# A change to a kernel

A Trainium2 kernel in raw Bass for eight cores. Each change is traced through the code before it is run; then its result is given, and at the end why.

## The inputs

From the reference program:

~~~python
D_MODEL = 2048
BATCH = 1
SEQ = 512
DEPTH = 1
CHUNK = 64
ATTN_WINDOW = 128
WINDOW_CHUNKS = ATTN_WINDOW // CHUNK
HEAD_DIM = 64
N_Q_HEADS = D_MODEL // (2 * HEAD_DIM)
N_KV_HEADS = 2
Q_PER_KV = N_Q_HEADS // N_KV_HEADS
ATTN_WIDTH = N_Q_HEADS * HEAD_DIM
KV_WIDTH = N_KV_HEADS * HEAD_DIM
POOL_WINDOWS = (2, 4, 8, 16)
POOL_WIDTH = D_MODEL // 2
N_POOL_GROUPS = len(POOL_WINDOWS)
POOL_GROUP = POOL_WIDTH // N_POOL_GROUPS
IN_WIDTH = ATTN_WIDTH + 2 * KV_WIDTH + POOL_WIDTH + 2 * D_MODEL
PEER_HEADS = 8
N_KEYS = 128
N_EXPERTS = N_KEYS * N_KEYS
PEER_QUERY_DIM = 256
PEER_HALF = PEER_QUERY_DIM // 2
PEER_TOPK = 16
PEER_TOKEN_BLOCK = 128
N_MOD = 6
RMS_EPS = 1e-6
kernel_name = "chunk_causal_hybrid_swa_pool_peer_block"
_drawn_inputs = setup_inputs
def setup_inputs(seed: int = 0) -> dict:
    key = jax.random.key(seed)
    ks = jax.random.split(key, 20)
    f32 = jnp.float32
    L, D = DEPTH, D_MODEL
    def nrm(k, shape, scale):
        return jax.random.normal(k, shape, f32) * scale
    return {
        "x": nrm(ks[0], (BATCH, SEQ, D), 1.0),
        "c": nrm(ks[1], (BATCH, D), 1.0),
        "w_ada": nrm(ks[2], (L, D, N_MOD * D), 0.5 * D ** -0.5),
        "b_ada": nrm(ks[3], (L, N_MOD * D), 0.01),
        "norm1_g": 1.0 + nrm(ks[4], (L, D), 0.05),
        "w_in": nrm(ks[5], (L, D, IN_WIDTH), D ** -0.5),
        "q_norm_g": 1.0 + nrm(ks[6], (L, HEAD_DIM), 0.05),
        "k_norm_g": 1.0 + nrm(ks[7], (L, HEAD_DIM), 0.05),
        "attn_sinks": nrm(ks[8], (L, N_Q_HEADS), 1.0),
        "pool_group_w": nrm(ks[9], (L, N_POOL_GROUPS, POOL_GROUP, POOL_GROUP), POOL_GROUP ** -0.5),
        "pool_scale": 1.0 + nrm(ks[10], (L, POOL_WIDTH), 0.1),
        "w_branch_attn": nrm(ks[11], (L, ATTN_WIDTH, D), ATTN_WIDTH ** -0.5),
        "w_branch_pool": nrm(ks[12], (L, POOL_WIDTH, D), POOL_WIDTH ** -0.5),
        "w_out": nrm(ks[13], (L, D, D), D ** -0.5),
        "norm2_g": 1.0 + nrm(ks[14], (L, D), 0.05),
        "w_query": nrm(ks[15], (L, D, PEER_HEADS * PEER_QUERY_DIM), D ** -0.5),
        "sub_keys": nrm(ks[16], (L, PEER_HEADS, 2, N_KEYS, PEER_HALF), PEER_HALF ** -0.5),
        "expert_down": nrm(ks[17], (L, N_EXPERTS, D), D ** -0.5),
        "expert_up": nrm(ks[18], (L, N_EXPERTS, D), (PEER_HEADS * PEER_TOPK) ** -0.5),
    }
def setup_inputs(seed=0):
    import zlib
    import numpy as np
    out = dict(_drawn_inputs(seed))
    spreads = {}
    factors = {'b_ada': 8.0,
     'norm1_g': 6.721,
     'q_norm_g': 8.0,
     'k_norm_g': 8.0,
     'attn_sinks': 8.0,
     'pool_scale': 3.853,
     'norm2_g': 8.0,
     'w_query': 3.842,
     'sub_keys': 3.865,
     'expert_down': 4.283,
     'expert_up': 3.845}
    for name, (base, spread) in spreads.items():
        noise = np.random.default_rng([zlib.crc32(name.encode()), seed]).standard_normal(out[name].shape)
        drawn = base * np.exp(spread * noise) if base else spread * noise
        out[name] = __import__('jax').numpy.asarray(drawn.astype(out[name].dtype))
    for name, factor in factors.items():
        out[name] = (out[name] * factor).astype(out[name].dtype)
    return out
~~~

## The kernel

This version passes the check below. Parts that the changes do not touch are left out, as marked.

~~~python
from contextlib import ExitStack
import numpy as np
import concourse.bass as bass
from concourse import mybir
F32 = mybir.dt.float32
U32 = mybir.dt.uint32
ALU = mybir.AluOpType
ACT = mybir.ActivationFunctionType
AX = mybir.AxisListType
P = 128
CORES = 8
D = 2048
C = D // P
T = 64
HD = 64
NQ, NKV = 16, 2
NH = NQ // NKV
AW, PW = NQ * HD, D // 2
WINDOWS = (2, 4, 8, 16)
NG = len(WINDOWS)
PG = PW // NG
PH, NK, TOPK = 8, 128, 16
PICKS = PH * TOPK // 2
HALF = D // 2
BANK = 512
EPS = 1e-6
SCALE = HD ** -0.5
MASKED = -1.0e30
NEG = -3.0e38
TILE = 2048
GROUPS = [("shift1_0", 8), ("shift1_1", 8), ("scale1_0", 8), ("scale1_1", 8),
          ("kv", 2), ("q", 8), ("pool", 8), ("ga_0", 8), ("ga_1", 8), ("gp_0", 8), ("gp_1", 8),
          ("wba_0", 4), ("wba_1", 4), ("wbp_0", 4), ("wbp_1", 4),
          ("gate1_0", 8), ("gate1_1", 8), ("out_0", 8), ("out_1", 8),
          ("shift2_0", 8), ("shift2_1", 8), ("scale2_0", 8), ("scale2_1", 8),
          ("query_0", 8), ("query_1", 8), ("gate2_0", 8), ("gate2_1", 8)]
FIRST, END, COUNT = {}, {}, dict(GROUPS)
_n = 0
for _name, _tiles in GROUPS:
    FIRST[_name], END[_name] = _n, _n + _tiles
    _n += _tiles
N_TILES = _n
RING = 12
PER = 4
PICK_GROUPS = PICKS // PER
GATHERS = [("down", n) for n in range(PER)]
for _g in range(PICK_GROUPS):
    if _g + 1 < PICK_GROUPS:
        GATHERS += [("down", PER * (_g + 1) + n) for n in range(PER)]
    GATHERS += [("up", PER * _g + n) for n in range(PER)]
GATHERS[-1:] = [("up_half", 0), ("up_half", 1)]
FINAL = [(0, 0, BANK), (1, 0, BANK // 2), (1, BANK // 2, BANK)]
PLACE = {what: N_TILES + n for n, what in enumerate(GATHERS)}
VEC = [("c", C), ("b_shift1", C), ("b_scale1", C), ("b_shift2", C), ("b_scale2", C), ("g1", C), ("g2", C),
       ("pool_scale", PW // P), ("sinks", NH), ("q_g", HD), ("k_g", HD), ("mask", P), ("window", NG * T),
       ("ident", P), ("token", T), ("same_token", P), ("iota", TOPK), ("eps", 1)]
VCOL, _n = {}, 0
for _name, _w in VEC:
    VCOL[_name] = slice(_n, _n + _w)
    _n += _w
VEC_W = _n
def build(nc, stream, vec_in, gate_in, x_rows, pool_w, keys_t, down, up, out):
    ctx = ExitStack()
    with ctx:
        def sem(name):
            return ctx.enter_context(nc.semaphore(name))
        BASE, LIMIT, KB = 16512, 229368, 1024
        def at(name, shape, off, dt=F32):
            size = 4
            for n in shape[1:]:
                size *= n
            assert BASE + off + size <= LIMIT, (name, off, size)
            return nc.alloc_sbuf_tensor_at(name, shape, dt, offset=BASE + off)
        vec = at("vec", [P, VEC_W], 0)
        o = 4 * KB
        assert 4 * VEC_W <= o
        gate_rows = at("gate_rows", [2 * 4, 2 * BANK], o)
        small = at("small", [P, 640], o + 4 * KB)
        cond_rep = at("cond_rep", [P, C, T], o + 6 * KB + 512)
        mod_row = [at(f"mod_row{k}", [P, 2, BANK], o + (10 + 4 * k) * KB + 512) for k in range(2)]
        o += 18 * KB + 512
        h_t = at("h_t", [P, C, P], o)
        h2_t = at("h2_t", [P, C, P], o)
        x1 = at("x1", [P, HALF], o + 8 * KB)
        gate = at("gate", [P, 2, BANK], o + 12 * KB)
        merged = at("merged", [P, HALF], o + 16 * KB)
        xn2 = at("xn2", [P, HALF], o + 16 * KB)
        m_t = at("m_t", [P, HALF // P, P], o + 20 * KB)
        x2_t = at("x2_t", [P, HALF // P, P], o + 20 * KB)
        sq2 = at("sq2", [P, HALF], o + 20 * KB)
        keys = at("keys", [P, 2 * PH, NK], o + 24 * KB)
        o += 32 * KB
        xr = at("xr", [P, D], o)
        pool_wt = at("pool_wt", [P, NG, 2, PG], o + 8 * KB)
        qn = at("qn", [P, NH, HD], o + 16 * KB)
        q_sq = at("q_sq", [P, NH, HD], o + 18 * KB)
        q_t = at("q_t", [P, NH // 2, P], o + 20 * KB)
        sc = at("sc", [P, 2, NH // 2, P], o + 22 * KB)
        p_t = at("p_t", [P, NH, P], o + 26 * KB)
        zp = at("zp", [P, PW], o + 30 * KB)
        pooled_t = at("pooled_t", [P, PW // P, T], o + 34 * KB)
        y_t = at("y_t", [P, AW // P, T], o + 36 * KB)
        yp_t = at("yp_t", [P, PW // P, T], o + 38 * KB)
        ga = at("ga", [P, 2, BANK], o + 40 * KB)
        gp = at("gp", [P, 2, BANK], o + 44 * KB)
        k_sq = at("k_sq", [P, NKV, HD], o + 48 * KB)
        kn = at("kn", [P, NKV, HD], o + 48 * KB + 512)
        v_rows = at("v_rows", [P, NKV * HD], o + 49 * KB)
        k_dup = at("k_dup", [P, NKV, 2, HD], o + 49 * KB + 512)
        k_t = at("k_t", [P, NKV, P], o + 50 * KB + 512)
        h2_rows = at("h2_rows", [P, D], o)
        q_rows = [at(f"q_rows{b}", [P, BANK], o + (8 + 2 * b) * KB) for b in range(2)]
        qr_t = [at(f"qr_t{b}", [P, 4, P], o + (12 + 2 * b) * KB) for b in range(2)]
        s_all = [at(f"s_all{b}", [P, 4, NK], o + (16 + 2 * b) * KB) for b in range(2)]
        s_rest = at("s_rest", [P, 4, NK], o + 20 * KB)
        cand = at("cand", [P, 2, TOPK, TOPK], o + 22 * KB)
        cand_rest = at("cand_rest", [P, 2, TOPK, TOPK], o + 24 * KB)
        pick = at("pick", [P, 4, TOPK, TOPK], o + 26 * KB)
        picked = at("picked", [P, 4, TOPK, TOPK], o + 30 * KB)
        val = at("val", [P, 4, TOPK], o + 34 * KB)
        val_at = at("val_at", [P, 4, TOPK], o + 34 * KB + 256, U32)
        val_at_f = at("val_at_f", [P, 4, TOPK], o + 34 * KB + 512)
        pos = at("pos", [P, 2, TOPK], o + 34 * KB + 768, U32)
        pos_ab = at("pos_ab", [P, 2, 2, TOPK], o + 35 * KB, U32)
        pos_f = at("pos_f", [P, 2, 2, TOPK], o + 35 * KB + 256)
        key_ij = at("key_ij", [P, 2, 2, TOPK], o + 35 * KB + 512)
        expert_f = at("expert_f", [P, 2, TOPK], o + 35 * KB + 768)
        expert = at("expert", [P, PICKS], o + 36 * KB, U32)
        half_f = at("half_f", [P, 2], o + 37 * KB + 512)
        half_row = at("half_row", [P, 2], o + 37 * KB + 544, U32)
        top = at("top", [P, 4, TOPK], o + 36 * KB + 256)
        weight = at("weight", [P, 4, TOPK], o + 36 * KB + 512)
        dots = at("dots", [P, PICKS], o + 36 * KB + 768)
        gelus = at("gelus", [P, PICKS], o + 37 * KB)
        acts = at("acts", [P, PICKS], o + 37 * KB + 256)
        DIAGS = 3
        diag = [at(f"diag{d}", [P, PER, T], o + (38 + d) * KB) for d in range(DIAGS)]
        o += 51 * KB + 512
        slot = [at(f"slot{s}", [P, TILE], o + 8 * KB * s) for s in range(RING)]
        def v(name):
            return vec[:, VCOL[name]]
        cursor = [0]
        def vector(width):
            cursor[0] += width
            assert cursor[0] <= 640
            return small[:, cursor[0] - width:cursor[0]]
        cond, c_sig = vector(C), vector(C)
        ss1, root1, rstd1 = vector(1), vector(1), vector(1)
        shift = [vector(C), vector(C)]
        scale = [vector(C), vector(C)]
        mul = [vector(C), vector(C)]
        k_ss, k_root, k_rstd = vector(NKV), vector(NKV), vector(NKV)
        q_ss, q_root, q_rstd = vector(NH), vector(NH), vector(NH)
        s_max, s_top, sink_d, sink_e, s_sum, s_den, s_inv = (vector(NH) for _ in range(7))
        ss2, root2, rstd2 = vector(1), vector(1), vector(1)
        w_sum, w_inv = vector(4), vector(4)
        bank = [ctx.enter_context(nc.psum_tensor(f"bank{b}", [P, BANK], F32)) for b in range(8)]
        def blocks(b, n):
            return bank[b][:, :].rearrange("p (n t) -> p n t", n=n)
        ident = v("ident")
        vec_landed, gate_landed, x_landed = sem("vec_landed"), sem("gate_landed"), sem("x_landed")
        pool_w_landed, keys_landed = sem("pool_w_landed"), sem("keys_landed")
        x_taken, x1_loaded = sem("x_taken"), sem("x1_loaded")
        tile_landed = [sem(f"tile_landed{s}") for s in range(RING)]
        tile_used = sem("tile_used")
        c_sig_ready, cond_ready = sem("c_sig_ready"), sem("cond_ready")
        ss1_ready, root1_ready, xn_ready = sem("ss1_ready"), sem("root1_ready"), sem("xn_ready")
        xt_done, xt_copied = sem("xt_done"), sem("xt_copied")
        rows_copied, cols_done, cols_read = sem("rows_copied"), sem("cols_done"), sem("cols_read")
        mod_ready = sem("mod_ready")
        h_even, h_odd = sem("h_even"), sem("h_odd")
        k_sq_ready, v_ready, k_ss_ready, k_root_ready = (sem("k_sq_ready"), sem("v_ready"), sem("k_ss_ready"),
                                                         sem("k_root_ready"))
        k_read, k_ready = sem("k_read"), sem("k_ready")
        q_sq_ready, q_ss_ready, q_root_ready = sem("q_sq_ready"), sem("q_ss_ready"), sem("q_root_ready")
        q_read, q_ready = sem("q_read"), sem("q_ready")
# ... lines 177 to 195 left out
        sub_done, sub_copied = sem("sub_done"), sem("sub_copied")
        experts_ready, top_ready, top_exp = sem("experts_ready"), sem("top_ready"), sem("top_exp")
        row_landed = [sem(f"row_landed{s}") for s in range(RING)]
        dots_done, gelu_done, diag_ready, ups_done = (sem("dots_done"), sem("gelu_done"), sem("diag_ready"),
                                                      sem("ups_done"))
        half_ready, sum_done = sem("half_ready"), sem("sum_done")
        final_ready, out_stored = sem("final_ready"), sem("out_stored")
        dve_step = sem("dve_step")
        def block_of(cc):
            return cc // 8 * 4 + cc % 4, cc // 4 % 2
        def row_landing(q):
            s = q % RING
            return sum(1 for n in range(N_TILES, q + 1) if n % RING == s)
        with nc.Block() as block:
            @block.sync
            def _(sp):
                def tiles(a, b):
                    for n in range(a, b):
                        if n >= RING:
                            sp.wait_ge(tile_used, n - RING + 1)
                        sp.dma_start(slot[n % RING][:, :], stream[n]).then_inc(tile_landed[n % RING], 16)
                sp.dma_start(vec[:, :], vec_in).then_inc(vec_landed, 16)
                tiles(0, 2)
                sp.dma_start(xr[:, :], x_rows).then_inc(x_landed, 16)
                tiles(2, END["scale1_0"])
                sp.dma_start(pool_wt[:, :, :, :], pool_w).then_inc(pool_w_landed, 16)
                tiles(END["scale1_0"], END["wbp_1"])
                sp.dma_start(gate_rows[:, :], gate_in).then_inc(gate_landed, 16)
                tiles(END["wbp_1"], END["out_1"])
                sp.dma_start(keys[:, :, :], keys_t).then_inc(keys_landed, 16)
                tiles(END["out_1"], N_TILES)
                for n, (g, a, z) in enumerate(FINAL):
                    cols = slice(g * BANK + a, g * BANK + z)
                    sp.wait_ge(final_ready, n + 1)
                    sp.dma_start(out[:, cols], x1[:, cols]).then_inc(out_stored, 16)
                sp.wait_ge(out_stored, 16 * len(FINAL))
            @block.gpsimd
            def _(pool):
                for g, (kind, n) in enumerate(GATHERS):
                    q = N_TILES + g
                    if kind == "down" and n % (PICKS // 2) == 0:
                        pool.wait_ge(experts_ready, n // (PICKS // 2) + 1)
                    last = q - RING
                    if last < N_TILES:
                        pool.wait_ge(tile_used, last + 1)
                    elif GATHERS[last - N_TILES][0] == "down":
                        pool.wait_ge(dots_done, GATHERS[last - N_TILES][1] + 1)
                    else:
                        pool.wait_ge(ups_done, GATHERS[last - N_TILES][1] + 1)
                    if kind == "up_half":
                        pool.wait_ge(half_ready, 1)
                        pool.indirect_dma_start(
                            slot[q % RING][:, 0:HALF], None, up.rearrange("e (g n) -> (e g) n", g=2),
                            bass.IndirectOffsetOnAxis(ap=half_row[:, n:n + 1], axis=0))\
                            .then_inc(row_landed[q % RING], 16)
                    else:
                        pool.indirect_dma_start(
                            slot[q % RING][:, :], None, down if kind == "down" else up,
                            bass.IndirectOffsetOnAxis(ap=expert[:, n:n + 1], axis=0))\
                            .then_inc(row_landed[q % RING], 16)
            @block.tensor
            def _(pe):
                def product(name, b, lhs, t0=0, t1=None, opened=False):
                    count = COUNT[name]
                    for t in range(t0, count if t1 is None else t1):
                        n = FIRST[name] + t
                        pe.wait_ge(tile_landed[n % RING], 16 * (n // RING + 1))
                        w = slot[n % RING][:, :].rearrange("p (c h n) -> p c h n", c=2, h=2)
                        for c in range(2):
                            cc = 2 * t + c
                            for h in range(2):
                                mm = pe.matmul(bank[b][h * T:(h + 1) * T, :], lhs(cc), w[:, c, h, :],
                                               start=(cc == 0 and not opened), stop=(cc == 2 * count - 1))
                        mm.then_inc(tile_used, 1)
                def cond_lhs(cc):
                    return cond_rep[:, cc, :]
                def gate_bias(b, row):
                    for h in range(2):
                        r = row + h
                        pe.matmul(bank[b][h * T:(h + 1) * T, :],
                                  gate_rows[:, BANK + r * T:BANK + (r + 1) * T], gate_rows[:, 0:BANK],
                                  start=True, stop=False)
                def mod_columns(k, b0):
                    for g in range(2):
                        for n in range(4):
                            mm = pe.transpose(bank[b0 + g][:, n * P:(n + 1) * P],
                                              mod_row[k][:, g, n * P:(n + 1) * P], ident)
                    mm.then_inc(cols_done, 1)
# ... lines 284 to 286 left out
                for g in range(2):
                    for h in range(2):
                        mm = pe.matmul(bank[2 + g][h * T:(h + 1) * T, :], ident[:, T:2 * T],
                                       xr[:, g * HALF + h * BANK:g * HALF + (h + 1) * BANK], start=True, stop=True)
                    mm.then_inc(x_taken, 1)
                product("shift1_0", 0, cond_lhs, t0=4)
# ... lines 293 to 318 left out
                def h_own(cc):
                    return h_t[:, cc, T:2 * T]
# ... lines 321 to 409 left out
                def half_columns(t):
                    def lhs(cc):
                        n, h = block_of(cc)
                        return t[:, n, h * T:(h + 1) * T]
                    return lhs
# ... lines 415 to 438 left out
                def h2_own(cc):
                    return h2_t[:, cc, 0:T]
# ... lines 441 to 449 left out
                def query_columns(b):
                    pe.wait_ge(qr_copied, b + 1)
                    pe.wait_ge(h2r_copied, 2 * b + 1)
                    for j in range(4):
                        mm = pe.transpose(bank[4 + 2 * b][:, j * P:(j + 1) * P],
                                          q_rows[b][:, j * P:(j + 1) * P], ident)
                    mm.then_inc(qrt_done, 1)
                def sub_scores(b):
                    pe.wait_ge(qrt_copied, b + 1)
                    pe.wait_ge(h2r_copied, 2 * b + 2)
                    for j in range(4):
                        for h in range(2):
                            head = 4 * b + 2 * h + j // 2
                            mm = pe.matmul(bank[5 + 2 * b][h * T:(h + 1) * T, j * NK:(j + 1) * NK],
                                           qr_t[b][:, j, h * T:(h + 1) * T], keys[:, 2 * head + j % 2, :],
                                           start=True, stop=True)
                    mm.then_inc(sub_done, 1)
# ... lines 467 to 481 left out
                def weighted_sum(n, g, rows):
                    for h in range(2):
                        mm = pe.matmul(bank[g][h * T:(h + 1) * T, :], diag[n // PER % DIAGS][:, n % PER, :],
                                       rows[:, h * BANK:(h + 1) * BANK], start=(n == 0), stop=(n == PICKS - 1))
                    return mm
                for n in range(PICKS - 1):
                    q = PLACE["up", n]
                    if n % PER == 0:
                        pe.wait_ge(diag_ready, n // PER + 1)
                    pe.wait_ge(row_landed[q % RING], 16 * row_landing(q))
                    weighted_sum(n, 0, slot[q % RING][:, 0:HALF])
# ... lines 493 to 498 left out
            def _(act):
                act.wait_ge(vec_landed, 16)
                act.activation(c_sig, v("c"), ACT.Sigmoid).then_inc(c_sig_ready, 1)
                for g in range(2):
                    act.wait_ge(x_taken, g + 1)
                    act.activation(x1[:, g * BANK:(g + 1) * BANK], bank[2 + g][:, :], ACT.Copy).then_inc(x1_loaded, 1)
                act.wait_ge(ss1_ready, 1)
                act.activation(root1, ss1, ACT.Sqrt, bias=v("eps"), scale=1.0 / D).then_inc(root1_ready, 1)
# ... lines 507 to 509 left out
                def mod_rows(k, name, b0):
                    for g in range(2):
                        act.wait_ge(tile_used, END[f"{name}_{g}"])
                        act.activation(mod_row[k][:, g, :], bank[b0 + g][:, :], ACT.Copy).then_inc(rows_copied, 1)
# ... lines 514 to 532 left out
                for h in range(2):
                    act.activation(zp[:, h * BANK:(h + 1) * BANK], bank[2 + h][:, :], ACT.Copy).then_inc(zp_ready, 1)
                act.wait_ge(kt_done, 1)
                act.activation(k_t[:, :, :].rearrange("p a k -> p (a k)"), bank[4][:, 0:NKV * P],
# ... lines 537 to 539 left out
                act.wait_ge(s_shifted, 1)
                act.activation(sc[:, :, :, :], sc[:, :, :, :], ACT.Exp).then_inc(s_exp, 1)
                act.wait_ge(sink_shifted, 1)
                act.activation(sink_e, sink_d, ACT.Exp).then_inc(sink_exp, 1)
                act.wait_ge(pooled_done, 1)
                act.activation(pooled_t[:, :, :], blocks(6, PW // P), ACT.Copy).then_inc(pooled_ready, 1)
# ... lines 546 to 573 left out
                for cc in range(1, C, 2):
                    n, h = block_of(cc)
                    act.activation(h2_t[:, cc, :].rearrange("p (a t) -> p a t", a=2),
                                   x2_t[:, n, h * T:(h + 1) * T].unsqueeze(1).to_broadcast([P, 2, T]),
                                   ACT.Identity, bias=shift[1][:, cc:cc + 1], scale=mul[1][:, cc:cc + 1])\
                       .then_inc(h2_odd, 1)
                def query_rows(b):
                    act.wait_ge(tile_used, END[f"query_{b}"])
                    act.activation(q_rows[b][:, :], bank[b][:, :], ACT.Copy).then_inc(qr_copied, 1)
                def query_scores(b):
                    act.wait_ge(qrt_done, b + 1)
                    act.activation(qr_t[b][:, :, :], blocks(4 + 2 * b, 4), ACT.Copy).then_inc(qrt_copied, 1)
                    act.wait_ge(sub_done, b + 1)
                    act.activation(s_all[b][:, :, :], blocks(5 + 2 * b, 4), ACT.Copy).then_inc(sub_copied, 1)
                query_rows(0)
                for b in range(4):
                    act.wait_ge(h2r_done, b + 1)
                    act.activation(h2_rows[:, b * BANK:(b + 1) * BANK], bank[4 + b][:, :], ACT.Copy)\
                       .then_inc(h2r_copied, 1)
                query_scores(0)
                query_rows(1)
                query_scores(1)
                act.wait_ge(top_ready, 1)
                act.activation(weight[:, :, :], weight[:, :, :], ACT.Exp).then_inc(top_exp, 1)
                for g in range(2):
                    act.wait_ge(tile_used, END[f"gate2_{g}"])
                    act.activation(gate[:, g, :], bank[2 + g][:, :], ACT.Copy).then_inc(gate2_ready, 1)
                for k in range(PICK_GROUPS):
                    act.wait_ge(dots_done, PER * (k + 1))
                    act.activation(gelus[:, PER * k:PER * (k + 1)], dots[:, PER * k:PER * (k + 1)],
                                   ACT.Gelu).then_inc(gelu_done, 1)
            @block.vector
            def _(dve):
                steps = [0]
                def step(ins):
                    steps[0] += 1
                    ins.then_inc(dve_step, 1)
                    dve.wait_ge(dve_step, steps[0])
                dve.wait_ge(c_sig_ready, 1)
                step(dve.tensor_tensor(cond, v("c"), c_sig, ALU.mult))
                dve.tensor_copy(cond_rep[:, :, :], cond.unsqueeze(2).to_broadcast([P, C, T])).then_inc(cond_ready, 1)
                dve.wait_ge(x_landed, 16)
                dve.tensor_tensor_reduce(h_t[:, :, :].rearrange("p c t -> p (c t)"), xr[:, :], xr[:, :], 1.0, 0.0,
                                         ALU.mult, ALU.add, accum_out=ss1).then_inc(ss1_ready, 1)
                dve.wait_ge(root1_ready, 1)
                step(dve.reciprocal(rstd1, root1))
                dve.wait_ge(x_taken, 2)
                dve.tensor_scalar(xr[:, :], xr[:, :], rstd1, None, ALU.mult).then_inc(xn_ready, 1)
                def from_banks(dst, b0, bias, done):
                    dve.wait_ge(cols_done, done)
                    for g in range(2):
                        ins = dve.tensor_tensor(
                            dst[:, 8 * g:8 * g + 8].rearrange("p (h n) -> p n h", h=2),
                            blocks(b0 + g, 4)[:, :, 0:P:T],
                            bias[:, 8 * g:8 * g + 8].rearrange("p (h n) -> p n h", h=2), ALU.add)
                    return ins
                def modulation(k, shift_bank, scale_bank):
                    from_banks(shift[k], shift_bank, v(f"b_shift{k + 1}"), 2 * k + 1).then_inc(cols_read, 1)
                    from_banks(scale[k], scale_bank, v(f"b_scale{k + 1}"), 2 * k + 2).then_inc(cols_read, 1)
                    dve.wait_ge(cols_read, 2 * k + 2)
                    dve.scalar_tensor_tensor(out=mul[k], in0=scale[k], scalar=1.0, in1=v(f"g{k + 1}"),
                                             op0=ALU.add, op1=ALU.mult).then_inc(mod_ready, 1)
                    dve.wait_ge(mod_ready, k + 1)
                modulation(0, 4, 6)
                dve.wait_ge(xt_copied, 4)
                for cc in range(0, C, 2):
                    dve.tensor_scalar(h_t[:, cc, :], h_t[:, cc, :], mul[0][:, cc:cc + 1], shift[0][:, cc:cc + 1],
                                      ALU.mult, ALU.add).then_inc(h_even, 1)
                dve.wait_ge(k_sq_ready, 1)
                dve.tensor_reduce(k_ss, k_sq[:, :, :], AX.X, ALU.add).then_inc(k_ss_ready, 1)
                dve.wait_ge(k_root_ready, 1)
                step(dve.reciprocal(k_rstd, k_root))
                dve.tensor_tensor(kn[:, :, :], bank[0][:, 0:NKV * HD].rearrange("p (a d) -> p a d", a=NKV),
                                  k_rstd.unsqueeze(2).to_broadcast([P, NKV, HD]), ALU.mult).then_inc(k_read, 1)
                dve.wait_ge(k_read, 1)
                for a in range(2):
                    dve.tensor_tensor(k_dup[:, :, a, :], kn[:, :, :],
                                      v("k_g").unsqueeze(1).to_broadcast([P, NKV, HD]), ALU.mult).then_inc(k_ready, 1)
                dve.wait_ge(q_sq_ready, 1)
                dve.tensor_reduce(q_ss, q_sq[:, :, :], AX.X, ALU.add).then_inc(q_ss_ready, 1)
                dve.wait_ge(q_root_ready, 1)
                step(dve.reciprocal(q_rstd, q_root))
                dve.tensor_tensor(qn[:, :, :], blocks(1, NH), q_rstd.unsqueeze(2).to_broadcast([P, NH, HD]),
                                  ALU.mult).then_inc(q_read, 1)
                dve.wait_ge(q_read, 1)
                dve.tensor_tensor(qn[:, :, :], qn[:, :, :], v("q_g").unsqueeze(1).to_broadcast([P, NH, HD]),
                                  ALU.mult).then_inc(q_ready, 1)
                heads = sc[:, :, :, :].rearrange("p r j k -> p (r j) k")
                def per_head(x):
                    return x.unsqueeze(2).to_broadcast([P, NH, P])
                dve.wait_ge(scores_done, 1)
                for r in range(2):
                    dve.scalar_tensor_tensor(out=sc[:, r, :, :], in0=blocks(6 + r, 4), scalar=SCALE,
                                             in1=v("mask").unsqueeze(1).to_broadcast([P, NH // 2, P]),
                                             op0=ALU.mult, op1=ALU.add).then_inc(scores_read, 1)
                dve.wait_ge(scores_read, 2)
                step(dve.tensor_reduce(s_max, heads, AX.X, ALU.max))
                step(dve.tensor_tensor(s_top, s_max, v("sinks"), ALU.max))
                dve.tensor_tensor(heads, heads, per_head(s_top), ALU.subtract).then_inc(s_shifted, 1)
                dve.tensor_tensor(sink_d, v("sinks"), s_top, ALU.subtract).then_inc(sink_shifted, 1)
                dve.wait_ge(s_exp, 1)
                step(dve.tensor_reduce(s_sum, heads, AX.X, ALU.add))
                dve.wait_ge(sink_exp, 1)
                step(dve.tensor_tensor(s_den, s_sum, sink_e, ALU.add))
                step(dve.reciprocal(s_inv, s_den))
                dve.tensor_tensor(heads, heads, per_head(s_inv), ALU.mult).then_inc(p_ready, 1)
                dve.wait_ge(linear_done, 1)
                dve.tensor_tensor(yp_t[:, :, :], blocks(4, PW // P),
                                  v("pool_scale").unsqueeze(2).to_broadcast([P, PW // P, T]),
                                  ALU.mult).then_inc(yp_ready, 1)
                def merged_g(g):
                    return merged[:, g * BANK:(g + 1) * BANK]
                dve.wait_ge(ga_ready, 2)
                for g in range(2):
                    dve.wait_ge(tile_used, END[f"wba_{g}"])
                    dve.tensor_tensor(merged_g(g), ga[:, g, :], bank[g][:, :], ALU.mult).then_inc(wba_read, 1)
                dve.wait_ge(gp_ready, 2)
                for g in range(2):
                    dve.wait_ge(tile_used, END[f"wbp_{g}"])
                    dve.tensor_tensor(gp[:, g, :], gp[:, g, :], bank[2 + g][:, :], ALU.mult).then_inc(wbp_read, 1)
                dve.wait_ge(wba_read, 2)
                dve.wait_ge(wbp_read, 2)
                dve.tensor_tensor(merged[:, :], merged[:, :], gp[:, :, :].rearrange("p g n -> p (g n)"),
                                  ALU.add).then_inc(merged_ready, 1)
                dve.wait_ge(gate1_ready, 2)
                dve.wait_ge(x1_loaded, 2)
                for g in range(2):
                    dve.wait_ge(tile_used, END[f"out_{g}"])
                    dve.tensor_tensor(gate[:, g, :], gate[:, g, :], bank[2 + g][:, :], ALU.mult).then_inc(out_read, 1)
                    dve.wait_ge(out_read, g + 1)
                    cols = slice(g * BANK, (g + 1) * BANK)
                    dve.tensor_tensor(x1[:, cols], x1[:, cols], gate[:, g, :], ALU.add).then_inc(x1_ready, 1)
                dve.wait_ge(x1_ready, 2)
                dve.tensor_tensor_reduce(sq2[:, :], x1[:, :], x1[:, :], 1.0, 0.0, ALU.mult, ALU.add,
                                         accum_out=ss2).then_inc(ss2_ready, 1)
                dve.wait_ge(root2_ready, 1)
                step(dve.reciprocal(rstd2, root2))
                dve.tensor_scalar(xn2[:, :], x1[:, :], rstd2, None, ALU.mult).then_inc(xn2_ready, 1)
                modulation(1, 6, 4)
                dve.wait_ge(x2t_copied, 2)
                for cc in range(0, C, 2):
                    n, h = block_of(cc)
                    dve.tensor_scalar(h2_t[:, cc, :].rearrange("p (a t) -> p a t", a=2),
                                      x2_t[:, n, h * T:(h + 1) * T].unsqueeze(1).to_broadcast([P, 2, T]),
                                      mul[1][:, cc:cc + 1], shift[1][:, cc:cc + 1],
                                      ALU.mult, ALU.add).then_inc(h2_even, 1)
                def choose(b):
                    s = s_all[b]
                    dve.wait_ge(sub_copied, b + 1)
                    for j in range(4):
                        ins = dve.max(val[:, j, 0:8], s[:, j, :])
                    step(ins)
                    for j in range(4):
                        dve.max_index(val_at[:, j, 0:8], val[:, j, 0:8], s[:, j, :])
                        ins = dve.match_replace(s_rest[:, j, :], val[:, j, 0:8], s[:, j, :], NEG)
                    step(ins)
                    for j in range(4):
                        ins = dve.max(val[:, j, 8:16], s_rest[:, j, :])
                    step(ins)
                    for j in range(4):
                        dve.max_index(val_at[:, j, 8:16], val[:, j, 8:16], s_rest[:, j, :])
                    v4 = val[:, :, :].rearrange("p (a s) k -> p a s k", a=2)
                    step(dve.tensor_tensor(
                        cand[:, :, :, :], v4[:, :, 0, :].unsqueeze(3).to_broadcast([P, 2, TOPK, TOPK]),
                        v4[:, :, 1, :].unsqueeze(2).to_broadcast([P, 2, TOPK, TOPK]), ALU.add))
                    t = top[:, 2 * b:2 * b + 2, :]
                    flat, rest = (x[:, :, :, :].rearrange("p a k m -> p a (k m)") for x in (cand, cand_rest))
                    for a in range(2):
                        ins = dve.max(t[:, a, 0:8], flat[:, a, :])
                    step(ins)
                    for a in range(2):
                        dve.max_index(pos[:, a, 0:8], t[:, a, 0:8], flat[:, a, :])
                        ins = dve.match_replace(rest[:, a, :], t[:, a, 0:8], flat[:, a, :], NEG)
                    step(ins)
                    for a in range(2):
                        ins = dve.max(t[:, a, 8:16], rest[:, a, :])
                    step(ins)
                    for a in range(2):
                        ins = dve.max_index(pos[:, a, 8:16], t[:, a, 8:16], rest[:, a, :])
                    step(ins)
                    dve.tensor_scalar(pos_ab[:, :, 0, :], pos[:, :, :], 4, None, ALU.logical_shift_right)
                    step(dve.tensor_scalar(pos_ab[:, :, 1, :], pos[:, :, :], TOPK - 1, None, ALU.bitwise_and))
                    dve.tensor_copy(pos_f[:, :, :, :], pos_ab[:, :, :, :])
                    step(dve.tensor_copy(val_at_f[:, :, :], val_at[:, :, :]))
                    step(dve.tensor_tensor(
                        pick[:, :, :, :].rearrange("p j k m -> p (j k) m"),
                        pos_f[:, :, :, :].rearrange("p a s k -> p (a s k)").unsqueeze(2)
                        .to_broadcast([P, 4 * TOPK, TOPK]),
                        v("iota").unsqueeze(1).to_broadcast([P, 4 * TOPK, TOPK]), ALU.is_equal))
                    step(dve.tensor_tensor(
                        picked[:, :, :, :], pick[:, :, :, :],
                        val_at_f[:, :, :].unsqueeze(2).to_broadcast([P, 4, TOPK, TOPK]), ALU.mult))
                    step(dve.tensor_reduce(key_ij[:, :, :, :].rearrange("p a s k -> p (a s k)"),
                                           picked[:, :, :, :].rearrange("p j k m -> p (j k) m"), AX.X, ALU.add))
                    step(dve.scalar_tensor_tensor(out=expert_f[:, :, :], in0=key_ij[:, :, 0, :], scalar=float(NK),
                                                  in1=key_ij[:, :, 1, :], op0=ALU.mult, op1=ALU.add))
                    dve.tensor_copy(expert[:, b * PICKS // 2:(b + 1) * PICKS // 2],
                                    expert_f[:, :, :].rearrange("p a k -> p (a k)")).then_inc(experts_ready, 1)
                choose(0)
                choose(1)
                for g in range(2):
                    ins = dve.tensor_scalar(half_f[:, g:g + 1], expert_f[:, 1, TOPK - 1:TOPK], 2.0, float(g),
                                            ALU.mult, ALU.add)
                step(ins)
                dve.tensor_copy(half_row[:, :], half_f[:, :]).then_inc(half_ready, 1)
                dve.tensor_tensor(weight[:, :, :], top[:, :, :], top[:, :, 0:1].to_broadcast([P, 4, TOPK]),
                                  ALU.subtract).then_inc(top_ready, 1)
                dve.wait_ge(top_exp, 1)
                step(dve.tensor_reduce(w_sum, weight[:, :, :], AX.X, ALU.add))
                step(dve.reciprocal(w_inv, w_sum))
                step(dve.tensor_tensor(weight[:, :, :], weight[:, :, :],
                                       w_inv.unsqueeze(2).to_broadcast([P, 4, TOPK]), ALU.mult))
                weights = weight[:, :, :].rearrange("p h k -> p (h k)")
                def weighted(k):
                    cols = slice(PER * k, PER * (k + 1))
                    dve.wait_ge(gelu_done, k + 1)
                    step(dve.tensor_tensor(acts[:, cols], gelus[:, cols], weights[:, cols], ALU.mult))
                    if k >= DIAGS:
                        dve.wait_ge(ups_done, PER * (k - DIAGS + 1))
                    dve.tensor_tensor(diag[k % DIAGS][:, :, :],
                                      v("token").unsqueeze(1).to_broadcast([P, PER, T]),
                                      acts[:, cols].unsqueeze(2).to_broadcast([P, PER, T]),
                                      ALU.mult).then_inc(diag_ready, 1)
                dve.wait_ge(h2r_copied, 4)
                for n in range(PICKS):
                    q = PLACE["down", n]
                    dve.wait_ge(row_landed[q % RING], 16 * row_landing(q))
                    row = slot[q % RING][:, :]
                    dve.tensor_tensor_reduce(row, row, h2_rows[:, :], 1.0, 0.0, ALU.mult, ALU.add,
                                             accum_out=dots[:, n:n + 1]).then_inc(dots_done, 1)
                    if n % PER == 0 and n:
                        weighted(n // PER - 1)
                weighted(PICK_GROUPS - 1)
                dve.wait_ge(gate2_ready, 2)
                for g, a, z in FINAL:
                    cols = slice(g * BANK + a, g * BANK + z)
                    dve.wait_ge(sum_done, g + 1)
                    step(dve.tensor_tensor(gate[:, g, a:z], gate[:, g, a:z], bank[g][:, a:z], ALU.mult))
                    dve.tensor_tensor(x1[:, cols], x1[:, cols], gate[:, g, a:z], ALU.add).then_inc(final_ready, 1)
def pair_tiles(w, col_a, col_b):
    k = w.shape[0] // P
    both = np.stack([w[:, col_a:col_a + BANK], w[:, col_b:col_b + BANK]], axis=1)
    return both.reshape(k // 2, 2, P, 2, BANK).transpose(0, 2, 1, 3, 4).reshape(k // 2, P, TILE)
def columns(vector):
    return vector.reshape(-1, P).T
def kernel(x, c, w_ada, b_ada, norm1_g, w_in, q_norm_g, k_norm_g, attn_sinks, pool_group_w, pool_scale,
           w_branch_attn, w_branch_pool, w_out, norm2_g, w_query, sub_keys, expert_down, expert_up):
# ... lines 821 to 832 left out
    for name, _ in GROUPS:
# ... lines 834 to 836 left out
        elif name == "q":
            part[:] = pair_tiles(w_z, 0, BANK)
        elif name == "pool":
            part[:] = pair_tiles(w_z, o_p, o_p + BANK)
        else:
            base, g = name.split("_")
            w, off = wide[base]
            part[:] = pair_tiles(w, off + int(g) * HALF, off + int(g) * HALF + BANK)
    bias = b_ada[0].reshape(6, D)
    vec = np.zeros((CORES, P, VEC_W), f32)
    for name, value in (("c", columns(c[0])), ("b_shift1", columns(bias[0])), ("b_scale1", columns(bias[1])),
# ... lines 848 to 850 left out
                        ("sinks", np.repeat(attn_sinks[0].reshape(NKV, NH // 2, 2).transpose(0, 2, 1)
                                            .reshape(NKV, NH), T, axis=0)),
                        ("q_g", q_norm_g), ("k_g", k_norm_g), ("ident", np.eye(P, dtype=f32)),
                        ("token", np.tile(np.eye(T, dtype=f32), (2, 1))),
                        ("same_token", np.tile(np.eye(T, dtype=f32), (2, 2))),
# ... lines 856 to 858 left out
    for core in range(CORES):
# ... lines 860 to 876 left out
    for core in range(CORES):
# ... lines 878 to 880 left out
    args = [nc.dram_tensor(n, list(in_maps[0][n].shape), F32, kind="ExternalInput").ap()
            for n in ("stream", "vec_in", "gate_in", "x_rows", "pool_w", "keys_t", "down", "up")]
    out = nc.dram_tensor("out", [P, HALF], F32, kind="ExternalOutput").ap()
# ... lines 884 to 889 left out
~~~

## The check

Each version is built for the chip and then run in the instruction-level simulator with its race detector on. The run must end, and the outputs must be finite and agree with the reference within bounds. A version can fail by a data race, a semaphore race, a deadlock, NaN or inf, wrong values, a read of memory that it has not written, or a refusal by the build. The simulator fills memory that was never written with NaN and refuses most reads of bytes that still belong to an earlier tile.

## Change 1, to the kernel above

~~~diff
--- before.py
+++ after.py
@@ -27,6 +27,7 @@
 SCALE = HD ** -0.5
 MASKED = -1.0e30
 NEG = -3.0e38
+N_EXPERTS = NK * NK
 TILE = 2048
 GROUPS = [("shift1_0", 8), ("shift1_1", 8), ("scale1_0", 8), ("scale1_1", 8),
           ("kv", 2), ("q", 8), ("pool", 8), ("ga_0", 8), ("ga_1", 8), ("gp_0", 8), ("gp_1", 8),
@@ -43,6 +44,10 @@
 RING = 12
 PER = 4
 PICK_GROUPS = PICKS // PER
+def picks_of(g):
+    return slice(g // 4 * TOPK + g % 4, (g // 4 + 1) * TOPK, 4)
+def column(n):
+    return n // TOPK * TOPK + n // PER % 4 + n % PER * 4
 GATHERS = [("down", n) for n in range(PER)]
 for _g in range(PICK_GROUPS):
     if _g + 1 < PICK_GROUPS:
@@ -88,6 +93,7 @@
         m_t = at("m_t", [P, HALF // P, P], o + 20 * KB)
         x2_t = at("x2_t", [P, HALF // P, P], o + 20 * KB)
         sq2 = at("sq2", [P, HALF], o + 20 * KB)
+        products_a = at("products_a", [P, D], o + 16 * KB)
         keys = at("keys", [P, 2 * PH, NK], o + 24 * KB)
         o += 32 * KB
         xr = at("xr", [P, D], o)
@@ -125,6 +131,7 @@
         pos_f = at("pos_f", [P, 2, 2, TOPK], o + 35 * KB + 256)
         key_ij = at("key_ij", [P, 2, 2, TOPK], o + 35 * KB + 512)
         expert_f = at("expert_f", [P, 2, TOPK], o + 35 * KB + 768)
+        no_row = at("no_row", [P, 2, TOPK], o + 37 * KB + 640)
         expert = at("expert", [P, PICKS], o + 36 * KB, U32)
         half_f = at("half_f", [P, 2], o + 37 * KB + 512)
         half_row = at("half_row", [P, 2], o + 37 * KB + 544, U32)
@@ -133,6 +140,7 @@
         dots = at("dots", [P, PICKS], o + 36 * KB + 768)
         gelus = at("gelus", [P, PICKS], o + 37 * KB)
         acts = at("acts", [P, PICKS], o + 37 * KB + 256)
+        products = [products_a, at("products_b", [P, D], o + 42 * KB)]
         DIAGS = 3
         diag = [at(f"diag{d}", [P, PER, T], o + (38 + d) * KB) for d in range(DIAGS)]
         o += 51 * KB + 512
@@ -246,12 +254,14 @@
                         pool.wait_ge(half_ready, 1)
                         pool.indirect_dma_start(
                             slot[q % RING][:, 0:HALF], None, up.rearrange("e (g n) -> (e g) n", g=2),
-                            bass.IndirectOffsetOnAxis(ap=half_row[:, n:n + 1], axis=0))\
+                            bass.IndirectOffsetOnAxis(ap=half_row[:, n:n + 1], axis=0),
+                            bounds_check=2 * N_EXPERTS - 1, oob_is_err=False)\
                             .then_inc(row_landed[q % RING], 16)
                     else:
                         pool.indirect_dma_start(
                             slot[q % RING][:, :], None, down if kind == "down" else up,
-                            bass.IndirectOffsetOnAxis(ap=expert[:, n:n + 1], axis=0))\
+                            bass.IndirectOffsetOnAxis(ap=expert[:, column(n):column(n) + 1], axis=0),
+                            bounds_check=N_EXPERTS - 1, oob_is_err=False)\
                             .then_inc(row_landed[q % RING], 16)
             @block.tensor
             def _(pe):
@@ -590,11 +600,15 @@
                     act.wait_ge(h2r_done, b + 1)
                     act.activation(h2_rows[:, b * BANK:(b + 1) * BANK], bank[4 + b][:, :], ACT.Copy)\
                        .then_inc(h2r_copied, 1)
+                def top_weights(b):
+                    act.wait_ge(top_ready, b + 1)
+                    w = weight[:, 2 * b:2 * b + 2, :]
+                    act.activation(w, w, ACT.Exp).then_inc(top_exp, 1)
                 query_scores(0)
                 query_rows(1)
+                top_weights(0)
                 query_scores(1)
-                act.wait_ge(top_ready, 1)
-                act.activation(weight[:, :, :], weight[:, :, :], ACT.Exp).then_inc(top_exp, 1)
+                top_weights(1)
                 for g in range(2):
                     act.wait_ge(tile_used, END[f"gate2_{g}"])
                     act.activation(gate[:, g, :], bank[2 + g][:, :], ACT.Copy).then_inc(gate2_ready, 1)
@@ -751,6 +765,9 @@
                     for a in range(2):
                         ins = dve.max_index(pos[:, a, 8:16], t[:, a, 8:16], rest[:, a, :])
                     step(ins)
+                    w = weight[:, 2 * b:2 * b + 2, :]
+                    dve.tensor_tensor(w, t, t[:, :, 0:1].to_broadcast([P, 2, TOPK]), ALU.subtract)\
+                       .then_inc(top_ready, 1)
                     dve.tensor_scalar(pos_ab[:, :, 0, :], pos[:, :, :], 4, None, ALU.logical_shift_right)
                     step(dve.tensor_scalar(pos_ab[:, :, 1, :], pos[:, :, :], TOPK - 1, None, ALU.bitwise_and))
                     dve.tensor_copy(pos_f[:, :, :, :], pos_ab[:, :, :, :])
@@ -767,6 +784,13 @@
                                            picked[:, :, :, :].rearrange("p j k m -> p (j k) m"), AX.X, ALU.add))
                     step(dve.scalar_tensor_tensor(out=expert_f[:, :, :], in0=key_ij[:, :, 0, :], scalar=float(NK),
                                                   in1=key_ij[:, :, 1, :], op0=ALU.mult, op1=ALU.add))
+                    dve.wait_ge(top_exp, b + 1)
+                    two = slice(2 * b, 2 * b + 2)
+                    step(dve.tensor_reduce(w_sum[:, two], w, AX.X, ALU.add))
+                    step(dve.reciprocal(w_inv[:, two], w_sum[:, two]))
+                    step(dve.tensor_tensor(w, w, w_inv[:, two].unsqueeze(2).to_broadcast([P, 2, TOPK]), ALU.mult))
+                    step(dve.tensor_scalar(no_row[:, :, :], w, 0.0, float(N_EXPERTS), ALU.is_equal, ALU.mult))
+                    step(dve.tensor_tensor(expert_f[:, :, :], expert_f[:, :, :], no_row[:, :, :], ALU.add))
                     dve.tensor_copy(expert[:, b * PICKS // 2:(b + 1) * PICKS // 2],
                                     expert_f[:, :, :].rearrange("p a k -> p (a k)")).then_inc(experts_ready, 1)
                 choose(0)
@@ -776,18 +800,11 @@
                                             ALU.mult, ALU.add)
                 step(ins)
                 dve.tensor_copy(half_row[:, :], half_f[:, :]).then_inc(half_ready, 1)
-                dve.tensor_tensor(weight[:, :, :], top[:, :, :], top[:, :, 0:1].to_broadcast([P, 4, TOPK]),
-                                  ALU.subtract).then_inc(top_ready, 1)
-                dve.wait_ge(top_exp, 1)
-                step(dve.tensor_reduce(w_sum, weight[:, :, :], AX.X, ALU.add))
-                step(dve.reciprocal(w_inv, w_sum))
-                step(dve.tensor_tensor(weight[:, :, :], weight[:, :, :],
-                                       w_inv.unsqueeze(2).to_broadcast([P, 4, TOPK]), ALU.mult))
                 weights = weight[:, :, :].rearrange("p h k -> p (h k)")
                 def weighted(k):
                     cols = slice(PER * k, PER * (k + 1))
                     dve.wait_ge(gelu_done, k + 1)
-                    step(dve.tensor_tensor(acts[:, cols], gelus[:, cols], weights[:, cols], ALU.mult))
+                    step(dve.tensor_tensor(acts[:, cols], gelus[:, cols], weights[:, picks_of(k)], ALU.mult))
                     if k >= DIAGS:
                         dve.wait_ge(ups_done, PER * (k - DIAGS + 1))
                     dve.tensor_tensor(diag[k % DIAGS][:, :, :],
@@ -799,7 +816,9 @@
                     q = PLACE["down", n]
                     dve.wait_ge(row_landed[q % RING], 16 * row_landing(q))
                     row = slot[q % RING][:, :]
-                    dve.tensor_tensor_reduce(row, row, h2_rows[:, :], 1.0, 0.0, ALU.mult, ALU.add,
+                    if n >= 2:
+                        dve.wait_ge(dots_done, n - 1)
+                    dve.tensor_tensor_reduce(products[n % 2][:, :], row, h2_rows[:, :], 1.0, 0.0, ALU.mult, ALU.add,
                                              accum_out=dots[:, n:n + 1]).then_inc(dots_done, 1)
                     if n % PER == 0 and n:
                         weighted(n // PER - 1)
~~~

### Trace

1. The diff in order.
 - `N_EXPERTS = NK * NK` = 16384.
 - `picks_of(g)` and `column(n)`: strided pick order inside a head.
 - `products_a` ([P, D], 8 KB, at 16 KB of the second region), `no_row` (128 B), `products_b` (8 KB, at 42 KB of the third region).
 - Pool: both gathers get `bounds_check` and `oob_is_err=False`; the full-row gather uses `column(n)`.
 - ACT: one Exp per half (`top_weights(b)`), placed before and after `query_scores(1)`; `top_ready` and `top_exp` now count to 2.
 - DVE: the subtract, sum, reciprocal and multiply move into `choose(b)`; `no_row` adds 16384 to `expert_f`; the old block goes; `weighted` reads `picks_of(k)`; dot products write `products[n % 2]` with a `dots_done` wait.

2. Do `column` and `picks_of` agree? For n = 4g+i, `column` gives g//4*16 + g%4 + 4i. `picks_of(g)` starts at g//4*16 + g%4 with step 4.
 - g=0: 0,4,8,12 on both sides.
 - g=6: 18,22,26,30; `column(24)` = 16+2+0 = 18.
 - g=15: slice(51,64,4) = 51,55,59,63; `column(63)` = 48+3+12 = 63.
 Each head's 16 columns are visited once. `weights` is "p (h k)" with h = 2b+a, and `expert` holds b*32 + a*16 + k, the same numbering. `dots`, `gelus`, `acts` and `diag` stay in visit order n, consistently.

3. Does pool read `expert` columns before they exist? It waits `experts_ready` 1 at n=0 and 2 at n=32. For n<32, `column(n)` ≤ 31; for n≥32 it is ≥32. The halves match the writes `expert[:, b*32:(b+1)*32]`. Those 32-column writes and the earlier gathers' index reads are disjoint.

4. The `up_half` pair uses `half_row`, from `expert_f[:, 1, TOPK - 1:TOPK]` times 2 plus g. That is b=1, a=1, k=15, column 63, and `column(63)` is 63, so it is the pick omitted from the full-row ups. Does a skipped pick stay skipped? With e+16384 the index is at least 32768, above 2*16384-1 = 32767. A kept pick gives at most 32767. Values stay below 2^24, hence exact in fp32.

5. What do skipped rows leave in a slot? The slot keeps older bytes. The first 12 gathers come after stream tiles that filled all 2048 columns on all partitions; later ones follow earlier gathers. So every byte was written, with finite inputs. DVE dots these bytes to a finite number, Gelu stays finite, and `weights` for that pick is exactly 0, since `no_row` tests that very value after the multiply by `w_inv`. `acts` is ±0, `diag` is 0, and 0 times finite weights adds 0 on PE. An underflowed weight thus contributes what it did before. The old code would have written products in place; now slots hold raw rows, also finite. `up_half` leaves `slot[:, 0:HALF]` from an older full fill.

6. Are the stale bytes ordered with their new reader? Pool reissues a slot after `tile_used`, `dots_done` or `ups_done` for its last reader, and that reader had waited for the earlier landing. The new reader waits `row_landed`. The chain covers the old writes. Each gather keeps `.then_inc(row_landed[...], 16)`, so counts are unchanged; a skipped row removes descriptors, and whether that disturbs the 16 increments the Trainium skill does not say.

7. `products_a` covers 16–24 KB of the second region: `merged`, `xn2`, `m_t`, `x2_t`, `sq2`. `gate` ends at 16 and `keys` begins at 24, so the still-live `x1` and `gate`, and also `keys`, are untouched. The last readers are the `h2_t` builders on ACT and DVE. The first dot follows `dve.wait_ge(h2r_copied, 4)`; those copies follow `h2r_done` transposes of `h2_t`. The PE waits on `h2_even`/`h2_odd` are left out, but `h2_t` cannot be transposed correctly without them.

8. `products_b` covers 42–50 KB of the third region: the second half of `ga`, `gp`, `k_sq`, `kn`, `v_rows` and part of `k_dup`. `diag` ends at 41 KB. These are attention-phase buffers, whose readers feed `merged`, then `x1`, then `h2_rows`, all before the same wait. `no_row` at 37 KB+640..768 lies between `half_row` (ends +552) and `diag0` at 38 KB. Earlier owner `y_t` (36–38 KB) feeds the branch product, long finished.

9. Product buffers reuse: dot n writes `products[n % 2]`, last written by n-2. The wait `dots_done, n - 1` means dots 0..n-2 are complete. n=2 waits 1; n=63 waits 62. The wait follows issued instructions, so no block. `row` is only read now, and pool's `dots_done` wait protects it.

10. Could the ACT order deadlock? ACT: scores(0), rows(1), Exp(0), scores(1), Exp(1). DVE `choose(0)` needs `sub_copied` 1, from scores(0), and raises `top_ready` to 1 without needing ACT again; later it waits `top_exp` 1. Exp(0) needs rows(1), hence PE's query_1 product, whose printed input waits concern tiles, not `choose`. Then scores(1) gives `sub_copied` 2 for `choose(1)`, which raises `top_ready` to 2 before waiting `top_exp` 2. PE lines 467–481 are left out, but PE's wait for `qrt_copied` 2 is only delayed until Exp(0). Pool waits on `experts_ready`, downstream. No cycle appears.

11. Weights data flow in `choose(b)`: `t` is complete after `step(ins)`; subtract writes `w` and increments `top_ready`; ACT exponentiates; DVE waits `top_exp, b + 1`. Reduce, reciprocal, multiply, `no_row` and the add into `expert_f` are each stepped, as is the `scalar_tensor_tensor` before. The skill's warning that DRAIN does not make a VectorE read-after-write safe is therefore met by the `dve_step` waits. In b=1 the DVE write touches columns 2:4 only, while Exp(0) on columns 0:2 has already been waited for. Each semaphore has one incrementer.

12. Did removal lose a wait? The old `top_exp` 1 preceded the weight chain; now both waits are inside `choose`, and `weighted(0)` reads `weights` after the stepped multiply of `choose(1)`. `half_f` reads `expert_f` after its stepped add.

13. Operand legality: `is_equal` then `mult` in one `tensor_scalar` on fp32 SBUF is a two-op arithmetic form. `w_sum[:, two]` is [P,2] against [P,2,16]. All operands start at partition 0, so the cross-quadrant VectorE hazard does not arise. Stepped column slices resemble the existing `0:P:T`.

14. Weighing: no certain fault is found. The riskiest new access is DVE and PE reading slots whose rows a bounded gather skipped; it closes on prior full writes of each slot and on the exactly zero weight from `ALU.is_equal`. Residual doubt sits with the simulator's treatment of skipped rows. The forecast is that the version passes.

Verdict before the run: it passes the check (chance of passing: 85 in 100).

### Result

The version passed the check. It also gave the right result on a Trainium2 chip.

## Why change 1 passed

A near version failed with a data race:

~~~text
RaceCondition: Single-core race (core 0)
WRITE(prod_banks) without proper synchronization with prior op WRITE(prod_banks) which is DVE instruction #161, but this WRITE is only synchronized with DVE instructions through #159.
Prior Instruction I-3051 : DVE TENSOR_TENSOR_REDUCE wait:S[row_landed2]>=16 out=[dt.float32@prod_banks_set:[[2048, 128], [1, 2048]], dt.float32@dots_109_set:[[64, 128], [1, 1]]] in=[dt.float32@slot2_117_set:[[2048, 128], [1, 2048]], dt.float32@h2_rows_83_set:[[2048, 128], [1, 2048]], 0, 1] isa_opcode=174 verify=True op_name=TENSOR_TENSOR_REDUCE rd1_en=True subdim=0 shape=CustomDveShape.TTSS imm2=0.0 row=1 perf_max=0 stateful=False 
[cut]
~~~

From that version to this one:

~~~diff
--- before.py
+++ after.py
@@ -94,4 +94,5 @@
         x2_t = at("x2_t", [P, HALF // P, P], o + 20 * KB)
         sq2 = at("sq2", [P, HALF], o + 20 * KB)
+        products_a = at("products_a", [P, D], o + 16 * KB)
         keys = at("keys", [P, 2 * PH, NK], o + 24 * KB)
         o += 32 * KB
@@ -140,4 +141,5 @@
         gelus = at("gelus", [P, PICKS], o + 37 * KB)
         acts = at("acts", [P, PICKS], o + 37 * KB + 256)
+        products = [products_a, at("products_b", [P, D], o + 42 * KB)]
         DIAGS = 3
         diag = [at(f"diag{d}", [P, PER, T], o + (38 + d) * KB) for d in range(DIAGS)]
@@ -161,11 +163,8 @@
         ss2, root2, rstd2 = vector(1), vector(1), vector(1)
         w_sum, w_inv = vector(4), vector(4)
-        low_banks = [ctx.enter_context(nc.psum_tensor(f"bank{b}", [P, BANK], F32)) for b in range(4)]
-        prod_banks = ctx.enter_context(nc.psum_tensor("prod_banks", [P, 4 * BANK], F32))
-        bank = [*low_banks, *(prod_banks[:, b * BANK:(b + 1) * BANK] for b in range(4))]
+        bank = [ctx.enter_context(nc.psum_tensor(f"bank{b}", [P, BANK], F32)) for b in range(8)]
         def blocks(b, n):
             return bank[b][:, :].rearrange("p (n t) -> p n t", n=n)
         ident = v("ident")
-        products = prod_banks[:, :]
         vec_landed, gate_landed, x_landed = sem("vec_landed"), sem("gate_landed"), sem("x_landed")
         pool_w_landed, keys_landed = sem("pool_w_landed"), sem("keys_landed")
@@ -818,5 +817,7 @@
                     dve.wait_ge(row_landed[q % RING], 16 * row_landing(q))
                     row = slot[q % RING][:, :]
-                    dve.tensor_tensor_reduce(products, row, h2_rows[:, :], 1.0, 0.0, ALU.mult, ALU.add,
+                    if n >= 2:
+                        dve.wait_ge(dots_done, n - 1)
+                    dve.tensor_tensor_reduce(products[n % 2][:, :], row, h2_rows[:, :], 1.0, 0.0, ALU.mult, ALU.add,
                                              accum_out=dots[:, n:n + 1]).then_inc(dots_done, 1)
                     if n % PER == 0 and n:
~~~

The easiest place to break was the scratch output of the dot products. The `tensor_tensor_reduce` of each dot writes a full 2048-column product, and 64 of them run on VectorE with little between them.

The near version sent every product to one PSUM tensor, `products = prod_banks[:, :]`, and between one dot and the next it waited only on `row_landed`, which says nothing of the earlier product, except where `weighted` runs. Its message names the pair's kind: a WRITE of `prod_banks` that conflicts with a prior WRITE by DVE instruction #161, while the later one is synchronized only through #159. The prior one waits on `row_landed2` and writes `prod_banks` and `dots`. The later instruction is cut off; likely it is the next dot product.

This version alternates `products[n % 2]` over two SBUF buffers and adds `dve.wait_ge(dots_done, n - 1)` for `n >= 2`. Dot n overwrites what dot n-2 wrote, and the count n-1 means dots 0 to n-2 have completed, so each write pair is ordered: n=2 waits for 1, n=63 for 62. Neighbouring dots use different buffers.

The deciding rule, from the message: two VectorE writes of the same bytes need a wait or an explicit drain between them even on one engine. The vector page agrees that queue order and DRAIN do not make a same-engine read-after-write safe. In the original kernel each dot wrote its own `row`, and reuse of a slot was ordered by `dots_done` and `row_landed`.

The trace in hindsight. Step 9 decided it: `products[n % 2]` was last written by n-2, and the wait for n-1 covers dots 0 to n-2. Recounted, 1 at n=2 and 62 at n=63 hold. Step 2's indices also hold: `column(24)` is 18 and `column(63)` is 63, and step 4's 32768 lies above 32767. The byte ranges in steps 7 and 8 hold too.



The pass settles for the simulator, and the chip run for that run, the doubt in step 6 about increments from skipped rows, if any index was out of bounds in those runs; the trace does not show that. Steps 7 and 10 rested partly on left-out PE lines.

To carry over. When an in-place VectorE product moves to shared scratch, check that a wait or an explicit drain before each write covers the last writer of the same buffer; with two buffers and a wait on the dots' own count, as here, dot n waits for n-1 completed dots.
